# A change to a kernel

A Trainium2 kernel in raw Bass. Each change is traced through the code before it is run; then its result is given, and at the end why.

## The inputs

From the reference program:

~~~python
D_MODEL = 1024
BATCH = 1
SEQ = 512
DEPTH = 2
N_META = 16
N_EVEN = (DEPTH + 1) // 2
N_ODD = DEPTH // 2
LRU_WIDTH = D_MODEL // 2
LRU_HEADS = 4
LRU_HEAD_DIM = LRU_WIDTH // LRU_HEADS
CONV_WIDTH = 4
LRU_C = 8.0
MLA_HEADS = 8
MLA_NOPE = 64
MLA_ROPE = 32
MLA_V = 64
MLA_Q_RANK = D_MODEL // 4
MLA_KV_RANK = D_MODEL // 8
ATTN_BLOCK = 128
EVEN_IN = 2 * LRU_WIDTH + MLA_Q_RANK + MLA_KV_RANK + MLA_ROPE
EVEN_MIX = LRU_WIDTH + MLA_HEADS * MLA_V
RET_HEADS = 4
RET_QK_DIM = D_MODEL // RET_HEADS
RET_V_DIM = 2 * RET_QK_DIM
RET_CHUNK = 128
RET_IN = 2 * RET_HEADS * RET_QK_DIM + 2 * RET_HEADS * RET_V_DIM
RET_MIX = RET_HEADS * RET_V_DIM
D_FF = 4 * D_MODEL
ROPE_BASE = 10000.0
DN_ALPHA = (2 * DEPTH) ** 0.25
DN_BETA = (8 * DEPTH) ** -0.25
EPS = 1e-5
NEG_INF = -1e30
N_MIXERS = 2
N_CONV_LAYERS = (DEPTH + N_MIXERS - 1) // N_MIXERS
N_ATTN_LAYERS = DEPTH // N_MIXERS
CONV_WIDTH_2 = 3
N_HEADS = 16
KV_LATENT = 128
N_IDX_HEADS = 8
IDX_DIM = 64
TOPK_MAX = 256
def setup_inputs(seed=0):
    out = dict(first_inputs(seed))
    for name, value in second_inputs(seed + 1).items():
        if name != "x":
            out[name + "_2"] = value
    return out
def setup_inputs(seed=0):
    import zlib
    import numpy as np
    out = dict(_drawn_inputs(seed))
    spreads = {}
    factors = {'ev_b_rg_a': 8.0,
     'ev_b_rg_x': 8.0,
     'ev_q_norm_g': 8.0,
     'ev_kv_norm_g': 8.0,
     'kv_norm_g_2': 8.0,
     'kidx_ln_g_2': 8.0,
     'kidx_ln_b_2': 8.0,
     'router_bg_2': 8.0,
     'router_be_2': 7.974}
    for name, (base, spread) in spreads.items():
        noise = np.random.default_rng([zlib.crc32(name.encode()), seed]).standard_normal(out[name].shape)
        drawn = base * np.exp(spread * noise) if base else spread * noise
        out[name] = __import__('jax').numpy.asarray(drawn.astype(out[name].dtype))
    for name, factor in factors.items():
        out[name] = (out[name] * factor).astype(out[name].dtype)
    return out
~~~

## The kernel

This version passes the check below. Parts that the changes do not touch are left out, as marked.

~~~python
import math
from contextlib import ExitStack, nullcontext
import numpy as np
import concourse.bass as bass
from concourse import mybir
F = mybir.dt.float32
FR = mybir.dt.float32r
U = mybir.dt.uint32
I = mybir.dt.int32
ALU = mybir.AluOpType
ACT = mybir.ActivationFunctionType
AX = mybir.AxisListType.X
# ... lines 13 to 19 left out
ARC = 17664
SPARE = 4112
TT = [(0, 128), (128, 128), (256, 128), (384, 128), (512, 16)]
# ... lines 23 to 35 left out
        self.at = {}
    def mark(self, *keys, by=1):
        self.n += by
        for k in keys:
            self.at[k] = self.n
        return self.sem, by
    def land(self, *keys):
        return self.mark(*keys, by=16)
# ... lines 44 to 61 left out
class Engine:
# ... lines 63 to 67 left out
    def wait_ge(self, sem, n):
        if not self.real or self.seen.get(sem.name, 0) >= n:
            return
        assert n > 0, sem.name
        self.e.wait_ge(sem, n)
        self.seen[sem.name] = n
# ... lines 74 to 95 left out
    def mset(self, o, v):
        return self.e.memset(o, v)
# ... lines 98 to 103 left out
    def dma(self, o, i):
        return self.e.dma_start(o, i)
# ... lines 106 to 125 left out
def program(nc, A, out):
    ctx = ExitStack()
    with ctx:
        def sb(name, shape, dt=F):
            return ctx.enter_context(nc.sbuf_tensor("sb_" + name, shape, dt))
        def signal(name):
            return Signal(ctx.enter_context(nc.semaphore("s_" + name)))
# ... lines 133 to 148 left out
        RTR = place("ret_r", ARC + SPARE, FR, 8448)
# ... lines 150 to 198 left out
        Xd = nc.dram_tensor("x_rows", (512, 1024), F, kind="Internal").ap()
        Yd = nc.dram_tensor("y_rows", (1024, 1024), F, kind="Internal").ap()
        Bd = nc.dram_tensor("bias_rows", (16, 640), F, kind="Internal").ap()
        ident_in, const_in, vrow_in, rope_in, gate_in, grow_in = (
# ... lines 203 to 210 stand in the diff
        tb_in = [signal(f"tb{i}_in") for i in range(4)]
        y_in = [signal(f"y{i}_in") for i in range(4)]
        y0_in = [signal(f"ya{i}_in") for i in range(4)]
        xg_in = [signal(f"xg{i}_in") for i in range(NG)]
        yy_out = [signal(f"yy{i}_out") for i in range(3)]
        lse_in = [signal(f"lse{i}_in") for i in range(2)]
        ovw_in, ovx_in, ovy_out = ([signal(f"{n}{l}") for l in range(2)] for n in ("ovw_in", "ovx_in", "ovy_out"))
        summed, turned, gated, normed, scored, weighed, ranked, upped, downed = (
            signal("pe_" + n) for n in
            ("summed", "turned", "gated", "normed", "scored", "weighed", "ranked", "upped", "downed"))
        act_emptied, dve_emptied = signal("act_emptied"), signal("dve_emptied")
        w_hi, w_lo, x_hi, x_lo = (signal(n) for n in ("w_hi", "w_lo", "x_hi", "x_lo"))
        dve_init, dve_lru, dve_ln, dve_soft, dve_rot, dve_ret, dve_rows, dve_dsa, dve_route, dve_moe = (
            signal("dve_" + n) for n in
            ("init", "lru", "ln", "soft", "rot", "ret", "rows", "dsa", "route", "moe"))
        act_lru, act_ln, act_soft, act_ret, act_rows, act_dsa, act_moe = (
            signal("act_" + n) for n in ("lru", "ln", "soft", "ret", "rows", "dsa", "moe"))
        pool_lru, pool_ln, pool_rot, pool_rows, pool_moe = (
            signal("pool_" + n) for n in ("lru", "ln", "rot", "rows", "moe"))
        ov_pe, ov_act, ov_dve, ov_pool = ([signal(f"ov_{n}{l}") for l in range(2)] for n in ("pe", "act", "dve", "pool"))
# ... lines 231 to 237 stand in the diff
        U_ = {}
        def emptied(e, key):
            if key in act_emptied:
                e.wait_ge(*act_emptied[key])
# ... lines 242 to 301 left out
        def load(e, n):
# ... lines 303 to 309 left out
            for s in srcs:
                c = s.shape[2]
                e.dma(v[:, :, at:at + c], s).then_inc(*slot_in[n % NSLOT].land(n))
# ... lines 313 to 326 left out
        def split_hi(e):
            p = e.part
            if p == len(PARTS):
                return
            e.part += 1
            e.wait_ge(*loaded(PARTS[p][0]))
            if p >= NWS:
                e.wait_ge(*summed["part", p - NWS])
            e.acp(halves_of(p)[0], part_view(p)).then_inc(*w_hi.mark(p))
        def split_lo(e):
            p = e.part
            if p == len(PARTS):
                return
            e.part += 1
            hi, lo = halves_of(p)
            e.wait_ge(*w_hi[p])
            e.tt(lo, part_view(p), hi.bitcast(F), ALU.subtract).then_inc(*w_lo.mark(p))
# ... lines 344 to 407 left out
        ar.at = 13740
        rb, onehot, lut = ar.take(16)[0:32], ar.take(2, 320)[0:32], ar.take(2, 320)[0:16]
        def start_sp(e):
            e.dma(ident, A["c_mats"][:, 0:128]).then_inc(*ident_in.land("all"))
            X = A["x"][0]
            e.dma(xt[0:16, 0, :], A["meta_tokens"]).then_inc(*x_in[0].land())
            e.dma(xt[16:128, 0, :], X[0:112, :]).then_inc(*x_in[0].land("all"))
            for i in range(1, 4):
                e.dma(xt[:, i, :], X[128 * i - 16:128 * i + 112, :]).then_inc(*x_in[i].land("all"))
            e.dma(xt[0:16, 4, :], X[496:512, :]).then_inc(*x_in[4].land("all"))
            for n in range(2):
                load(e, n)
            e.dma(cst[:, 128:768], A["c_mats"][:, 128:768]).then_inc(*const_in.land())
            e.dma(cst[:, 768:1024], A["c_onesn"]).then_inc(*const_in.land("all"))
            e.dma(rb, A["rel_bias_2"]).then_inc(*lut_in.land())
            e.dma(onehot, A["c_onehot"].rearrange("p (a b) -> p a b", a=2)).then_inc(*lut_in.land("all"))
# ... lines 424 to 437 left out
        def tables_pe(e, side):
# ... lines 439 to 442 left out
            e.wait_ge(*lut_in["all"])
# ... lines 444 to 446 left out
        def start_act(e):
            e.wait_ge(*dve_init["vrow"])
            r = 0
            for name, n in VROWS:
# ... lines 451 to 456 left out
                e.dma(vrow[r:r + n, :], src).then_inc(*vrow_in.land("all"))
# ... lines 458 to 474 left out
        def start_dve(e):
            e.mset(vrow[:, :], 0.0).then_inc(*dve_init.mark("vrow"))
            e.mset(eps5, 1e-5).then_inc(*dve_init.mark())
            e.mset(eps6, 1e-6).then_inc(*dve_init.mark("eps"))
            e.mset(tmpA[:, :, :], 0.0).then_inc(*dve_init.mark("tmp"))
            for f in range(8):
# ... lines 481 to 488 left out
                e.tt(HS[:, 1, f, :], hT[:, f, :], HS[:, 0, f, :].bitcast(F), ALU.subtract).then_inc(*x_lo.mark(("x", f)))
# ... lines 490 to 495 left out
        def start_pool(e):
# ... lines 497 to 499 left out
            for i, name in enumerate(GROWS[2:4]):
                e.dma(sm[:, 320 + 8 * i:328 + 8 * i], A[name][0].rearrange("(p o) -> p o", o=8)).then_inc(*grow_in.land())
# ... lines 502 to 506 left out
            e.dma(Bd.rearrange("h (a b) -> h a b", a=2), lut).then_inc(*lut_out.land("all"))
# ... lines 508 to 527 left out
        def gates_pe(e, side, c):
            e.wait_ge(*gate_in["all"])
            e.wait_ge(*dve_lru["conv", c])
            for g, vv in (("r", va), ("i", vx)):
# ... lines 532 to 534 left out
                t.then_inc(*gated.mark((g, c)))
        def rms_pe(e, side, what):
# ... lines 537 to 542 left out
            t.then_inc(*normed.mark(("rms", what)))
# ... lines 544 to 570 left out
        def gates_act(e, c):
            for g, dst, name in (("r", RG, "ev_b_rg_a"), ("i", IG, "ev_b_rg_x")):
                e.wait_ge(*gated[g, c])
# ... lines 574 to 581 left out
        def rms_act(e, what):
            _, n, _, root = RMS[what]
            e.wait_ge(*normed["rms", what])
            e.act(halves(root), whole(U_["rms", what], T1), ACT.Sqrt, scale=1.0 / n, bias=eps5).then_inc(
                *act_emptied.mark(("rms", what)))
        def even_act(e):
# ... lines 588 to 592 left out
            for m in range(4, 11):
# ... lines 594 to 600 left out
                if m == 9:
                    e.wait_ge(*lut_out["all"])
# ... lines 603 to 687 left out
        def even_pool(e):
            e.wait_ge(*turned["vt"])
            e.dma(C96[0:96, :], A["c_rope96"][0]).then_inc(*rope_in.land())
            e.dma(S96[0:96, :], A["c_rope96"][1]).then_inc(*rope_in.land("all"))
# ... lines 692 to 710 left out
        ar.at = 0
        KT = ar.take(8, T1)
        ar.at = base0
# ... lines 714 to 716 left out
        ar.at = base0 + 8 * T1
# ... lines 718 to 767 left out
        def mla_pe(e, units):
# ... lines 769 to 780 left out
            for step, x in mla_order():
# ... lines 782 to 850 left out
                if step == "o":
# ... lines 852 to 861 left out
                    for j in ((0,), (1, 4), (2, 3))[c]:
                        q0, jn = 128 * j, TT[j][1]
# ... lines 864 to 872 left out
        def mla_act(e):
            for step, x in mla_order():
# ... lines 875 to 909 left out
                if step == "l":
# ... lines 911 to 915 left out
                    for i in range(4):
                        h = 4 * x + i
                        e.dma(QH[96:97, h, :], LROW[i:i + 1, x, :]).then_inc(
                            *lse_in[x].land(*(range(4 * x, 4 * x + 4) if i == 3 else [])))
                if step == "t":
# ... lines 921 to 923 left out
                    if h >= 2:
                        e.wait_ge(*weighed["mla", 3 * h - 4])
# ... lines 926 to 934 left out
                if step == "e":
                    e.wait_ge(*weighed["mla", 6 * x + 5])
                    e.acp(halves(HS[:, 0, 4 + x, :]), whole(U_["o", x], T1)).then_inc(*x_hi.mark(("mix0", 4 + x)))
        def mla_dve(e):
            e.mset(sm[:, 100:260], 1.0).then_inc(*dve_soft.mark())
            e.wait_ge(*dve_soft.now)
            for step, x in mla_order():
                if step == "mix":
                    e.wait_ge(*x_hi["mix0", x])
                    e.tt(HS[:, 1, x, :], XC[:, x, :], HS[:, 0, x, :].bitcast(F), ALU.subtract).then_inc(
# ... lines 945 to 952 left out
                if step == "rot":
                    e.wait_ge(*dve_emptied["qturn", x])
                    e.wait_ge(*pool_rot["q", x])
                    e.tt(QH[0:96, x, :], QH[0:96, x, :], rots[x % 2], ALU.add).then_inc(*dve_soft.mark(("q", x)))
                if step == "s":
                    these = blocks_of(step, x)
                    e.wait_ge(*scored["mla", these[-1]])
# ... lines 960 to 976 left out
                if step == "t":
                    u = U_["t", x]
                    e.wait_ge(*scored["t", x])
# ... lines 980 to 987 left out
                if step == "e":
                    hi, lo = HS[:, 0, 4 + x, :], HS[:, 1, 4 + x, :]
                    e.wait_ge(*x_hi["mix0", 4 + x])
                    e.tt(halves(lo), whole(U_["o", x], T1), halves(hi).bitcast(F), ALU.subtract).then_inc(
                        *dve_emptied.mark(("o", x)))
        def more_rows_pool(e, g):
            k = KT[96:128, 4 * g:4 * g + 4, :]
            e.mset(k, 0.0).then_inc(*pool_rot.mark())
            e.wait_ge(*pool_rot.now)
            e.mset(k[0:1], 1.0).then_inc(*pool_rot.mark(("krows", g)))
            e.wait_ge(*pool_rot["krows", g])
        def mla_pool(e):
            for step, x in mla_order():
                if step == "turn":
                    e.wait_ge(*turned["qturn", x])
                    e.tt(QH[0:96, x, :], QH[0:96, x, :], C96[0:96, :], ALU.mult).then_inc(*pool_rot.mark(("q", x)))
                    if x == 1:
                        e.wait_ge(*pool_rot["q", 1])
# ... lines 1006 to 1073 left out
        def raw_dve(e, l, m):
# ... lines 1075 to 1077 left out
            if ks:
                o, v = raw_vectors(l, 1, ks)
                e.tt(o, v, raw_vectors(l, 0, ks)[0].bitcast(F), ALU.subtract).then_inc(
                    *x_lo.mark(("raw vectors", l, ks[0])))
            e.stt(raw_of(l, 1, m)[:, 0:T], of_norm(hT[:, m, :], l), vec(g + "_g", 8 * c + m),
                  raw_of(l, 0, m)[:, 0:T].bitcast(F), ALU.mult, ALU.subtract).then_inc(*x_lo.mark(("raw", l, m)))
# ... lines 1084 to 1099 left out
        def normed_act(e, key, at, o, fn, signal, mark):
            e.wait_ge(*dve_ln["z", key])
            e.act(o, o, fn, scale=-1.0, bias=raw_vector_of(at)[1]).then_inc(*signal.mark(mark))
# ... lines 1103 to 1123 left out
        def ln_stats_pe(e, l):
# ... lines 1125 to 1135 left out
            t.then_inc(*normed.mark(("mean", l)))
        def ln_root_pe(e, uc, l):
# ... lines 1138 to 1145 left out
            t.then_inc(*normed.mark(("rs", l)))
        def ln_hooks(e, units, l):
            return {2: lambda: ln_stats_pe(e, l), 4: lambda: ln_root_pe(e, units.take(e, ("rs", l)), l)}
        def ln_act(e, l, vectors, finish):
# ... lines 1150 to 1155 left out
            for x, what in zip(mean_rows(l), ("mean", "rs")):
                e.wait_ge(*normed[what, l])
# ... lines 1158 to 1178 left out
        def ln_dve(e, l, finish):
# ... lines 1180 to 1185 left out
            e.wait_ge(*normed["mean", l])
# ... lines 1187 to 1209 left out
            def lower(m):
                e.wait_ge(*x_hi["ln", l, m])
                e.stt(of_norm(HS[:, 1, m, :], l), of_norm(hT[:, m, :], l), vec(g + "_b", 8 * c + m),
                      of_norm(HS[:, 0, m, :], l).bitcast(F), ALU.add, ALU.subtract).then_inc(*x_lo.mark(("ln", l, m)))
# ... lines 1214 to 1307 left out
        def mlp_dve(e, l):
            T = span(2 * l)[1]
            for hf in range(2):
                for m in ups(hf):
# ... lines 1312 to 1317 left out
                    e.tt(BR[:, 1, i, 0:T], x, BR[:, 0, i, 0:T].bitcast(F), ALU.subtract).then_inc(
                        *x_lo.mark(("ff", l, hf, i)))
                for m in range(8):
                    out_splits(e, split_lo, m)
# ... lines 1322 to 1334 left out
        def out0_act(e):
            for m in range(8):
                split_hi(e)
# ... lines 1338 to 1340 left out
        def out0_dve(e):
            for m in range(8):
                split_lo(e)
# ... lines 1344 to 1350 left out
        def rows_of_ret(x, at, a, b):
            return x[:, at:at + a * b].rearrange("p (a b) -> p a b", a=a)
        YR = rows_of_ret(RT, 0, 16, T2)
        VTH, VTL = (rows_of_ret(RTR, at, 5, 512) for at in (8192, 10752))
        ST_AT = (0, 512, 912, 1184, 1328)
# ... lines 1356 to 1361 stand in the diff
        def upper_of_qk(i):
            return QH_[:, i, :] if i < 2 else KH_[:, i - 2, :]
        def qk_part(x, i):
            return late(x[:, i, :]) if i < 2 else x[:, i, :]
        vT = tmpA[:, 0:4, :]
# ... lines 1367 to 1375 left out
        def qk_copy(m):
            x, u = qk[:, qk_row(m), :], U_["od", m]
# ... lines 1378 to 1382 left out
        def ret_norm_pe(e, units, h):
            u = units.take(e, ("rms", h))
            e.wait_ge(*dve_ret["sq", h])
            e.mm(u[:, 0:T2], ones, late(ta0), True, True).then_inc(*normed.mark(("ret", h)))
        def ret_turn_pe(e, units, h, i):
            t0, tn = TT[i]
            u = units.take(e, ("vt", h, i))
            for f in range(4):
                emptied(e, ("od", 16 + 4 * h + f))
                t = e.tp(u[0:tn, 128 * f:128 * f + 128], vT[:, f, t0:t0 + tn], ident)
            t.then_inc(*turned.mark(("vt", h, i)))
        def ret_scores_pe(e, units, h, j):
            j0, jn = TT[j]
# ... lines 1396 to 1398 left out
            for k in range(2):
                o, kh, kl = u[0:jn, 0:T1 - a], KH_[:, k, j0:j0 + jn], QKL[:, 2 + k, j0:j0 + jn]
# ... lines 1401 to 1403 left out
            t.then_inc(*scored.mark(("ret", h, j)))
        def ret_pe(e, units):
            for h in range(4):
                q_cols, k_cols = ([c] for c in qk_cols(h))
                if h == 0:
                    dense_all(e, "od", q_cols, 8, raw_x(1, 16), T2, units, True, ln_hooks(e, units, 1), raw=True)
                    dense_all(e, "od", k_cols, 8, raw_x(1), T1, units, False, raw=True)
                else:
                    dense_all(e, "od", q_cols, 8, late_x(1), T2, units, False)
                    for n, m in enumerate(dense(e, "od", k_cols, 8, ln_x(1), T1, units, False)):
                        if n == 0:
                            ret_norm_pe(e, units, h - 1)
                dense_all(e, "od", vg_cols(h)[:2], 8, ln_x(1), T1, units, False)
                for n, m in enumerate(dense(e, "od", vg_cols(h)[2:], 8, late_x(1), T2, units, False)):
                    for i in ((0, 1, 2), (3, 4), (), ())[n]:
                        ret_turn_pe(e, units, h, i)
                    for j in ((), (0,), (1, 2, 3, 4), ())[n]:
                        ret_scores_pe(e, units, h, j)
                for f in range(4):
# ... lines 1423 to 1430 stand in the diff
                        e.mm(u[:, a - 16:T2], vh, ph, j == 0, False)
                        e.mm(u[:, a - 16:T2], vh, pl, False, False)
                        t = e.mm(u[:, a - 16:T2], vl, ph, False, j == 4)
                    t.then_inc(*weighed.mark(("ret", h, f)))
# ... lines 1435 to 1446 left out
        def mix1_of(k, half):
            return (HS, YS)[k // 8][:, half, k % 8, :]
# ... lines 1449 to 1456 left out
        def ret_scaled_act(e, h):
            e.wait_ge(*normed["ret", h])
            e.act(late(ta0), U_["rms", h][:, 0:T2], ACT.Sqrt, scale=1.0 / 512, bias=eps5).then_inc(
                *act_emptied.mark(("rms", h)))
        def ret_first(n):
            m = (0, 1, 8, 9)[n]
            return ("od", m), qk_half(qk[:, qk_row(m), :], m // 8), T2 if m < 8 else T1
# ... lines 1464 to 1472 left out
        def ret_act(e):
            def late_hi(ks):
                for k in ks:
                    e.wait_ge(*pool_rot["y", k // 4, k % 4])
                    e.acp(late(mix1_of(k, 0)), YR[:, k, :]).then_inc(*x_hi.mark(("mix1", k)))
            for h in range(4):
                for n, m in enumerate(tiles(qk_cols(h))):
                    if h > 0 or n >= 3:
                        split_hi(e)
# ... lines 1482 to 1484 left out
                    if h > 0 and m % 2:
                        e.wait_ge(*summed["od", m])
                        e.acp(*qk_copy(m)).then_inc(*act_emptied.mark(("od", m)))
                    if h > 0 and n == 0:
                        ret_squares_act(e, h - 1)
                    if h > 0 and n == 2:
                        ret_scaled_act(e, h - 1)
                split_hi(e)
                if h > 0:
# ... lines 1494 to 1500 stand in the diff
                        e.act(YR[:, m - 32, :], U_["od", m][:, 0:T2], ACT.Silu).then_inc(
                            *act_emptied.mark(("od", m)))
                    elif m % 2:
                        e.acp(halves(vT[:, m % 4, :]), whole(U_["od", m], T1)).then_inc(*act_emptied.mark(("od", m)))
                    if h == 0:
                        biased_act(e, 1, n)
                    for i in ((), (0, 1), (2, 3))[n] if n < 3 else ():
                        e.wait_ge(*dve_rot["rope", h, 2 * (i // 2)])
                        e.acp(upper_of_qk(i), qk_part(qk, i)).then_inc(*act_ret.mark(("upper", h, i)))
# ... lines 1510 to 1516 stand in the diff
                if h == 3:
                    late_hi(range(8))
                for f in range(4):
                    e.wait_ge(*weighed["ret", h, f])
# ... lines 1521 to 1523 left out
            split_hi(e)
            ret_scaled_act(e, 3)
            split_hi(e)
            late_hi(range(12, 13))
            split_hi(e)
            late_hi(range(13, 16))
            for m in range(8):
                two_first_splits(e, split_hi, m, 1)
# ... lines 1532 to 1548 left out
        def ret_dve(e):
            def late_lo(ks):
                for k in ks:
                    e.wait_ge(*x_hi["mix1", k])
                    e.tt(late(mix1_of(k, 1)), YR[:, k, :], late(mix1_of(k, 0)).bitcast(F), ALU.subtract).then_inc(
                        *x_lo.mark(("mix1", k)))
            for h in range(4):
                for n, m in enumerate(tiles(qk_cols(h))):
                    if h > 0 or n >= 3:
                        split_lo(e)
                    if h == 0 and n >= 2:
                        ret_first_dve(e, n)
                    if h > 0 and m % 2 == 0:
                        e.wait_ge(*summed["od", m])
                        e.cp(*qk_copy(m)).then_inc(*dve_emptied.mark(("od", m)))
# ... lines 1564 to 1568 left out
                split_lo(e)
                if h > 0:
                    for f in range(4):
                        e.wait_ge(*pool_rot["y", h - 1, f])
                e.wait_ge(*rot_in["all"])
                for z in (0, 2):
                    x1, x2, s, t0, t1 = (qk_half(x, z) for x in (qk[:, z, :], qk[:, z + 1, :], sR, ta0, ta1))
                    m = (2 * h if z == 0 else 8 + 2 * h)
                    emptied(e, ("od", m))
                    if z == 2:
                        e.wait_ge(*dve_rot["rope", h, 0])
# ... lines 1580 to 1585 stand in the diff
                    e.wait_ge(*pool_rot["x2", h, z])
                    e.tt(x2, x2, t0, ALU.add).then_inc(*dve_rot.mark(("rope", h, z)))
# ... lines 1588 to 1594 stand in the diff
                        e.cp(halves(vT[:, m % 4, :]), whole(U_["od", m], T1)).then_inc(*dve_emptied.mark(("od", m)))
                    for i in ((0, 1), (2, 3))[n - 2] if n in (2, 3) else ():
                        e.wait_ge(*act_ret["upper", h, i])
                        e.tt(qk_part(QKL, i), qk_part(qk, i), upper_of_qk(i).bitcast(F), ALU.subtract).then_inc(
                            *dve_rot.mark(("lower", h, i)))
                    for i in ((0, 1, 2), (3, 4), (), ())[n - 4] if n >= 4 else ():
                        tn = TT[i][1]
                        e.wait_ge(*act_ret["vt", h, i])
                        e.tt(VTL[0:tn, i, :], U_["vt", h, i][0:tn, 0:512], VTH[0:tn, i, :].bitcast(F),
                             ALU.subtract).then_inc(*dve_emptied.mark(("vt", h, i)))
                    js = ((), (0,), (1, 2, 3, 4), ())[n - 4] if n >= 4 else ()
                    for j in js:
                        j0, jn = TT[j]
                        a = max(j0, 16)
                        e.wait_ge(*scored["ret", h, j])
                        e.wait_ge(*decay_in[h])
                        e.stt(ret_weights(RT, 1, j), U_["s", h, j][0:jn, 0:T1 - a], 1.0 / 16.0, Dt[0:jn, a - j0:T1 - j0],
                              ALU.mult, ALU.mult).then_inc(*dve_emptied.mark(("s", h, j)))
                    for j in js:
                        e.wait_ge(*act_ret["p", h, j])
                        e.tt(ret_weights(RTR, 1, j), ret_weights(RT, 1, j), ret_weights(RTR, 0, j).bitcast(F),
# ... lines 1616 to 1619 left out
            split_lo(e)
            ret_root_dve(e, 3)
            split_lo(e)
            ret_scaled_dve(e, 3)
            late_lo(range(12, 13))
            split_lo(e)
            late_lo(range(13, 16))
            for m in range(8):
                two_first_splits(e, split_lo, m, 1)
# ... lines 1629 to 1634 left out
        def ret_pool(e):
            e.wait_ge(*summed[("w2", 0, 1), 7])
            e.dma(cR, A["c_ropeR"][0]).then_inc(*rot_in.land())
            e.dma(sR, A["c_ropeR"][1]).then_inc(*rot_in.land("all"))
            for h in range(4):
                if h > 0:
                    e.wait_ge(*dve_emptied["s", h - 1, 4])
                e.dma(Dt, A["c_decay"][h]).then_inc(*decay_in.land(h))
                if h > 0:
                    ret_scaled_pool(e, h - 1)
                e.wait_ge(*rot_in["all"])
                for z in (0, 2):
                    for i in range(2):
# ... lines 1648 to 1653 stand in the diff
            for f in range(4):
                y = YR[:, 4 * h + f, :]
                e.wait_ge(*dve_ret["o", h, f])
                e.wait_ge(*act_emptied["od", 32 + 4 * h + f])
                e.tt(y, y, late(vT[:, f, :]), ALU.mult).then_inc(*pool_rot.mark(("y", h, f)))
        ar = Arena()
        X = ar.take(4, 1024)
# ... lines 1661 to 1669 left out
        def rows_tile(m):
            return [X[:, :, 512 * h + 64 * m:512 * h + 64 * m + 64].rearrange("p t (a o) -> p t a o", o=4) for h in range(2)]
# ... lines 1672 to 1749 left out
        def bn(e, t, i):
            e.e.bn_stats(stats(t)[0][:, 6 * i:6 * i + 6], grid(X[:, t, 128 * i:128 * i + 1], (512, 2), (1, 128))).then_inc(*dve_rows.mark())
# ... lines 1752 to 1765 left out
        def centre_dve(e, t, key):
# ... lines 1767 to 1769 left out
            e.ts(X[:, t, :], X[:, t, :], mv[:, 0:1], rs, ALU.subtract, ALU.mult).then_inc(
                *dve_rows.mark(("centred", key, t)))
        def centre_act(e, t, key):
            st, mv, rs = stats(t)
            if t == 1:
                e.wait_ge(*dve_rows["shift", key, t])
                e.wait_ge(*turned["x", key, t, 7])
                e.act(X[:, t, :], X[:, t, :], ACT.Identity, scale=rs, bias=mv[:, 0:1]).then_inc(
                    *act_rows.mark(("centred", key, t)))
        def centred(key, t):
            return act_rows["centred", key, t] if t == 1 and key[1] == 0 else dve_rows["centred", key, t]
        def turn_pe(e, units, key):
            us = [units.take(e, ("bank", key, i)) for i in range(4)]
            for t in range(4):
                e.wait_ge(*centred(key, t))
# ... lines 1785 to 1806 left out
        def turn_dve(e, key, parts):
# ... lines 1808 to 1813 left out
            if parts:
                for f in range(8):
                    e.wait_ge(*x_hi["rows", f])
                    e.tt(HS[:, 1, f, 16:T1], xT(f), HS[:, 0, f, 16:T1].bitcast(F), ALU.subtract).then_inc(
                        *x_lo.mark(("rows", f)))
        def gb_rows(e, l):
            e.wait_ge(*wused(l, PLACES))
            for i in range(2):
                e.dma(GB[0:1, i, :], A[GROWS[i]][l:l + 1, :]).then_inc(*gb_in.land(l))
        def gb_pe(e, units, l):
            e.wait_ge(*gb_in[l])
# ... lines 1825 to 1899 left out
        def router_means_pe(e, l):
            e.wait_ge(*dve_route["sums", l])
            e.mm(router_means(), onesn, router_sums(), True, True).then_inc(*ranked.mark(("means", l)))
        def router_centre_dve(e, l):
            w, u = router_view(l), router_means()
            e.wait_ge(*ranked["means", l])
            e.cp(router_shift(), u[:, 72:144]).then_inc(*dve_route.mark(("shift sums", l)))
            e.tt(w, w, grid(u[:, 0:72], (0, 8), (1, 72)), ALU.subtract).then_inc(*dve_route.mark(("router", l)))
        def router_shift_dve(e, l):
            e.wait_ge(*bias_in[l])
# ... lines 1910 to 1912 left out
        def finish_sp(e, l):
            bb = bias_row()
            e.wait_ge(*summed[("proj", l), 0])
            e.dma(bb[:, 0:8], spread(A["router_bg_2"], 8 * l, 8)).then_inc(*bias_in.land())
            e.dma(bb[:, 8:72], spread(A["router_be_2"], 64 * l, 64)).then_inc(*bias_in.land(l))
        ar.at = base
# ... lines 1919 to 1945 left out
        def conv_act(e):
# ... lines 1947 to 1963 left out
            for t in range(4):
                e.wait_ge(*turned["rows", t, 1])
                e.act(dealt(X[:, t, :])[:, 64:128], in_order(U_["rows", t, 1][:, 0:512]), ACT.Identity, scale=ALPHA).then_inc(*act_emptied.mark(("rows", t, 1)))
            proj_act(e, 0, 8)
            finish_act(e, 0)
        def conv_dve(e):
            for m in CMS:
# ... lines 1971 to 1993 left out
                if m < 8:
# ... lines 1995 to 1998 left out
                    e.tt(YS[:, 1, m, 0:512], v, YS[:, 0, m, 0:512].bitcast(F), ALU.subtract).then_inc(
                        *x_lo.mark(("conv", m)))
            for t in range(4):
                e.wait_ge(*turned["rows", t, 0])
                e.ts(dealt(X[:, t, :])[:, 0:64], in_order(U_["rows", t, 0][:, 0:512]), ALPHA, None, ALU.mult).then_inc(*dve_emptied.mark(("rows", t, 0)))
            proj_dve(e, 0, 8)
            finish_dve(e, 0)
        def conv_pool(e):
            e.wait_ge(*summed[("w2", 1, 1), 7])
            e.mset(ub[:, :, 0:2], 0.0).then_inc(*pool_rows.mark("pad"))
        ar.at = base - 2048
# ... lines 2010 to 2044 left out
        def dsa_pe(e, units):
# ... lines 2046 to 2061 left out
            for i in range(1, 4):
# ... lines 2063 to 2065 left out
                for h in range(8):
                    p = 64 * (h % 2)
                    u = units.take(e, ("idx", i, h))
                    e.mm(u[:, 0:n], qi[p:p + 64, h // 2, 128 * i:128 * i + 128], kT[p:p + 64, 0:n], True,
                         True).then_inc(*scored.mark(("idx", i, h)))
# ... lines 2071 to 2075 left out
            for x in range(-5, 64):
# ... lines 2077 to 2091 left out
                if x >= 0:
# ... lines 2093 to 2099 left out
                    q.then_inc(*weighed.mark(("dsa", x)))
# ... lines 2101 to 2114 left out
        def dsa_act(e):
# ... lines 2116 to 2137 left out
            for i in range(1, 4):
                n = 128 * (i + 1)
                for h in range(8):
                    y = 8 * i + h
                    e.wait_ge(*scored["idx", i, h])
# ... lines 2143 to 2147 left out
            for x in range(-3, 64):
# ... lines 2149 to 2156 left out
                if 0 <= x + 1 < 64:
                    n = 128 * ((x + 1) % 4 + 1)
                    e.wait_ge(*turned["dp", x + 1])
                    if x + 1 >= 2:
                        e.wait_ge(*weighed["dsa", x - 1])
                    e.acp(PTd[:, (x + 1) % 2, 0:n], U_["dp", x + 1][:, 0:n]).then_inc(*act_emptied.mark(("dp", x + 1)))
                if x >= 0 and x % 4 == 3:
                    e.wait_ge(*weighed["dsa", x])
# ... lines 2165 to 2173 left out
        def dsa_dve(e):
            for t in range(4):
# ... lines 2176 to 2180 left out
                e.wait_ge(*norm_in["g"])
# ... lines 2182 to 2236 left out
            for x in range(-3, 64):
                if x in (0, 1):
                    split_lo(e)
                if x + 3 < 64:
# ... lines 2241 to 2244 left out
                    e.wait_ge(*scored["dsa", x + 3])
# ... lines 2246 to 2260 left out
            for k in range(16):
                e.wait_ge(*x_hi["dsa", k])
                H_ = (HS, YS)[k // 8]
                e.tt(H_[:, 1, k % 8, 0:512], oT[k], H_[:, 0, k % 8, 0:512].bitcast(F), ALU.subtract).then_inc(
# ... lines 2265 to 2267 left out
        def dsa_pool(e):
            for h in range(16):
                i = h % 4
                src = bass.AP(Bd.tensor, 640 * h, [[1, 128], [1, 512]])
                e.wait_ge(*lut_out["all"])
# ... lines 2273 to 2275 left out
                e.dma(TB[:, i, :], src).then_inc(*tb_in[i].land(h))
        def late_gb(e):
            e.wait_ge(*x_lo["dsa", 15])
            e.dma(GB2[:, 0, :], spread(A["ln2_g_2"], 0, 1024)).then_inc(*late_in.land())
            e.dma(GB2[:, 1, :], spread(A["ln2_b_2"], 0, 1024)).then_inc(*late_in.land("all"))
        def dsa_sp(e):
            e.wait_ge(*dve_rows["y1", (0, 1), 3])
            e.dma(G3[:, 0:128], spread(A["kv_norm_g_2"], 0, 128)).then_inc(*norm_in.land())
            e.dma(G3[:, 128:192], spread(A["kidx_ln_g_2"], 0, 64)).then_inc(*norm_in.land())
            e.dma(G3[:, 192:256], spread(A["kidx_ln_b_2"], 0, 64)).then_inc(*norm_in.land("g"))
        ar.at = base
# ... lines 2287 to 2292 left out
        ar.at = base
# ... lines 2294 to 2296 left out
        at = [0]
# ... lines 2298 to 2371 left out
        def moe_load(e, l, n):
# ... lines 2373 to 2380 left out
            elif i in (17, 18):
                e.wait_ge(*(wused(0, last_in(0, i)) if l == 1 else weighed["ret", 3, 3]))
# ... lines 2383 to 2394 left out
            e.dma(dst, src).then_inc(*wsignal(l, n).land(("moe", l, n)))
# ... lines 2396 to 2412 left out
        def last_rows(e):
            e.wait_ge(*pool_rows["x", 2, 3])
            for i in range(2):
                e.dma(GB[0:1, i, :], A[GROWS[2 + i]][1:2, :]).then_inc(*last_in_rows.land("all"))
# ... lines 2417 to 2429 left out
        def route_pe(e, units, l):
# ... lines 2431 to 2448 left out
            q.then_inc(*ranked.mark(("cum", l)))
# ... lines 2450 to 2452 left out
            q.then_inc(*ranked.mark(("idx", l)))
# ... lines 2454 to 2492 left out
        def moe_pe(e, units, l):
            route_pe(e, units, l)
            for x in range(-1, 65):
# ... lines 2496 to 2503 left out
                if 0 <= x < 64:
# ... lines 2505 to 2511 left out
                    a.then_inc(*upped.mark(("w1", l, x)))
                    b.then_inc(*upped.mark((l, x)))
                if x == 12:
                    gb_pe(e, units, l)
                if x == 3:
                    u = units.take(e, ("more idx", l))
                    index_mm(e, u, 16, Bk, [dve_route["more onehot", l]] * 2).then_inc(*ranked.mark(("more idx", l)))
                if x >= 1:
# ... lines 2520 to 2522 left out
                    e.wait_ge(*act_emptied["hT", l, d])
                    a, b = down_mm(e, units, ("y", l, d), hhT[:, d % 2], wplace(l, n).rearrange("p (o n) -> p o n", o=2))
                    a.then_inc(*downed.mark(("left", l, d)))
                    b.then_inc(*downed.mark((l, d)))
# ... lines 2527 to 2532 stand in the diff
            for c in range(8):
                e.wait_ge(*(dve_route["first", l, c] if c < 4 else dve_route["second", l]))
                e.act(EA[:, 64 * c:64 * c + 64], E_[:, 64 * c:64 * c + 64], ACT.Identity, scale=aid[:, c:c + 1]).then_inc(
                    *act_moe.mark(("ea", l)))
# ... lines 2537 to 2540 left out
            for x in range(-1, 65):
                if x >= 1:
                    d = x - 1
                    e.wait_ge(*turned["hT", l, d])
                    if d >= 2:
                        e.wait_ge(*downed[l, d - 2])
                    e.acp(hhT[:, d % 2], halves(U_["hT", l, d][:, 0:2 * CAP])).then_inc(*act_emptied.mark(("hT", l, d)))
                if 0 <= x < 64:
                    e.wait_ge(*upped["w1", l, x])
# ... lines 2550 to 2555 left out
                if x == 26:
                    for t in range(4):
                        e.wait_ge(*pool_rows["x", 2 * l, 3])
                        e.act(X[:, t, :], X[:, t, :], ACT.Identity, scale=ALPHA).then_inc(*act_moe.mark(("alpha", l)))
                if x >= 1:
                    d = x - 1
                    e.wait_ge(*downed["left", l, d])
# ... lines 2563 to 2571 left out
        def route_dve(e, l):
# ... lines 2573 to 2623 left out
            e.wait_ge(*ranked["cum", l])
# ... lines 2625 to 2637 left out
            e.wait_ge(*ranked["idx", l])
# ... lines 2639 to 2706 left out
        def moe_dve(e, l):
            e.wait_ge(*grow_in["all"])
            route_dve(e, l)
            for x in range(-1, 65):
                n = x + 1
                if n < 64:
                    e.wait_ge(*turned["xgT", l, n])
                    if n >= 2:
                        e.wait_ge(*upped[l, n - 2])
                    columns_dve(e, l, dve_moe, xgT[:, n % 2], U_["xgT", l, n]).then_inc(*dve_emptied.mark(("xgT", l, n)))
                if 0 <= x < 64:
                    d = hs[CAP:2 * CAP, x % 2, :]
                    e.wait_ge(*act_emptied["up", l, x])
                    e.wait_ge(*upped[l, x])
# ... lines 2721 to 2724 left out
                if x == 3:
                    e.wait_ge(*ranked["more idx", l])
# ... lines 2727 to 2730 left out
                if x >= 1:
                    d = x - 1
                    e.wait_ge(*downed[l, d])
# ... lines 2734 to 2738 left out
            e.mset(sm[:, 242:243], 0.0).then_inc(*dve_moe.mark(("end", l)))
        def gather(e, dst, b):
            return e.e.indirect_dma_start(dst, None, Xh, bass.IndirectOffsetOnAxis(ap=ig[:, b:b + 1], axis=0),
                                          bounds_check=1023, oob_is_err=False)
        def scatter(e, src, b):
            return e.e.indirect_dma_start(Yh, bass.IndirectOffsetOnAxis(ap=isc[:, b:b + 1], axis=0), src, None,
                                          bounds_check=2047, oob_is_err=False)
# ... lines 2746 to 2758 stand in the diff
            if l == 1:
                e.wait_ge(*dve_rows["scaled", 7])
            e.mset(xg[:, :, :], 0.0).then_inc(*pool_moe.mark())
# ... lines 2762 to 2767 stand in the diff
            for x in range(-1, 65):
                n = x + 1
                if n + NG < 64 and n < 64:
                    e.wait_ge(*turned["xgT", l, n])
                    gather(e, xg[:, n % NG, :], n + NG).then_inc(*xg_in[n % NG].land((l, n + NG)))
# ... lines 2773 to 2781 left out
            e.mset(sm[:, 241:242], 0.0).then_inc(*pool_moe.mark(("end", l)))
        def over_run(e, l, block):
# ... lines 2784 to 2786 left out
            with e.e.If(n > 0):
                e.wait_ge(*downed[l, 63])
# ... lines 2789 to 2799 left out
        def over_sp(e, l, j):
# ... lines 2801 to 2803 left out
            for c in range(3):
                W = EW[l][c][bass.ds(x, 1), :, :] if e.real else EW[l][c][0:1, :, :]
                i = e.dma(ovw[:, c, :], W.rearrange("a (p o) n -> (a p) (o n)", o=2 if c == 2 else 8))
# ... lines 2807 to 2841 left out
        def over_pool(e, l, j):
# ... lines 2843 to 2847 left out
            e.mset(sm[:, 240:241], 0.0).then_inc(*ov_pool[l].mark(("end", j)))
            e.wait_ge(*ov_pool[l]["end", j])
        def combine_act(e, l):
# ... lines 2851 to 2855 left out
            for t in range(4 if l else 3):
# ... lines 2857 to 2860 left out
                e.act(copy, X[:, t, :], ACT.Identity, scale=-1.0 / 1024, acc=less).then_inc(*act_rows.mark())
                e.wait_ge(*act_rows.now)
                e.act(copy, X[:, t, :], ACT.Square, bias=less, acc=var).then_inc(*act_rows.mark())
# ... lines 2864 to 2867 left out
        def combine_dve(e, l, last):
# ... lines 2869 to 2881 left out
            def close(t):
# ... lines 2883 to 2895 left out
                else:
                    e.ts(x, x, mv[:, 0:1], rs, op, ALU.mult).then_inc(*dve_rows.mark(("centred", key, t)))
# ... lines 2898 to 2915 left out
        def combine_sp(e, l):
            e.wait_ge(*pool_moe["end", l])
            e.wait_ge(*dve_moe["end", l])
            e.wait_ge(*downed[l, 63])
            for d in (61, 62, 63):
                e.wait_ge(*yy_out[d % 3][l, d])
            for t in range(4):
                e.dma(YL[t][0], Yd[128 * t:128 * t + 128, :]).then_inc(*y0_in[t].land(l))
                e.dma(YL[t][1], Yd[512 + 128 * t:640 + 128 * t, :]).then_inc(*y_in[t].land(l))
# ... lines 2925 to 2983 left out
        def sync(e):
# ... lines 2985 to 3003 left out
            for t in range(4):
                e.wait_ge(*dve_rows["out", t])
                e.dma(out[0, 128 * t:128 * t + 128, :], YL[t][0]).then_inc(*out_done.land("all"))
            e.wait_ge(*out_done["all"])
# ... lines 3008 to 3048 left out
        return (np.arange(T1, dtype=f)[None, :] * inv[:, None]).astype(f)
# ... lines 3050 to 3088 left out
~~~

## The check

Each version is built for the chip and then run in the instruction-level simulator with its race detector on. The run must end, and the outputs must be finite and agree with the reference within bounds. A version can fail by a data race, a semaphore race, a deadlock, NaN or inf, wrong values, a read of memory that it has not written, or a refusal by the build. The simulator fills memory that was never written with NaN and refuses most reads of bytes that still belong to an earlier tile. The race detector takes semaphore waits and drains, with what follows from them, as order. Queue order serves between TensorE's matmuls and transposes, except in the row-tile case below; on another engine it does not order a compute instruction's write after an earlier compute instruction's read, whatever the distance. It also counts as data races, when nothing orders them, two engines on one PSUM bank and 32-partition quadrant, reads included; two matmuls from different row tiles of one tiling mode into one bank and quadrant; and two Pool instructions in which different Q7 cores both read or both write the same 16 partitions, the cores being counted from each operand's start partition. A wait on an engine's compute instruction covers its earlier compute instructions. Most reads of SBUF or PSUM bytes last written under another tensor's name are refused, padding included.

## Change 1, to the kernel above

~~~diff
--- before.py
+++ after.py
@@ -203,8 +203,8 @@
             signal(n + "_in") for n in ("ident", "const", "vrow", "rope", "gate", "grow"))
         x_in = [signal(f"x{i}_in") for i in range(5)]
         late_in, last_in_rows = signal("late_in"), signal("last_in")
-        rot_in, decay_in, gb_in, bias_in, norm_in, rows_out, lut_in, lut_out, out_done = (
-            signal(n) for n in ("rot_in", "decay_in", "gb_in", "bias_in", "norm_in", "rows_out", "lut_in", "lut_out",
+        rot_in, decay_in, gb_in, bias_in, norm_in, rows_out, act_rows_out, lut_in, lut_out, out_done = (
+            signal(n) for n in ("rot_in", "decay_in", "gb_in", "bias_in", "norm_in", "rows_out", "act_rows_out", "lut_in", "lut_out",
                                "out_done"))
         slot_in = [signal(f"slot{i}_in") for i in range(NSLOT)]
         more_in = [signal(f"more{i}_in") for i in range(15)]
@@ -231,7 +231,7 @@
         every = [x for s in (slot_in, more_in, tb_in, y0_in, y_in, xg_in, yy_out, lse_in, x_in, ovw_in, ovx_in, ovy_out,
                              ov_pe, ov_act, ov_dve, ov_pool) for x in s]
         every += [late_in, last_in_rows, ident_in, const_in, vrow_in, rope_in, gate_in, grow_in, rot_in, decay_in, gb_in, bias_in, norm_in,
-                  rows_out, lut_in, lut_out, out_done, summed, turned, gated, normed, scored, weighed, ranked, upped, downed,
+                  rows_out, act_rows_out, lut_in, lut_out, out_done, summed, turned, gated, normed, scored, weighed, ranked, upped, downed,
                   act_emptied, dve_emptied, w_hi, w_lo, x_hi, x_lo, dve_init, dve_lru, dve_ln, dve_soft,
                   dve_rot, dve_ret, dve_rows, dve_dsa, dve_route, dve_moe, act_lru, act_ln, act_soft, act_ret, act_rows,
                   act_dsa, act_moe, pool_lru, pool_ln, pool_rot, pool_rows, pool_moe]
@@ -1356,6 +1356,8 @@
         Dt, cR, sR = (RT[:, at:at + T1] for at in (16000, 16528, 17056))
         qk, QKL = (rows_of_ret(x, 17584, 4, T1) for x in (RT, RTR))
         QH_, KH_ = rows_of_ret(RTR, 19696, 2, T2), rows_of_ret(RTR, 20720, 2, T1)
+        def last_weights(x, half):
+            return x[:, 13312 + 1344 * half + ST_AT[4]:13312 + 1344 * half + ST_AT[4] + 16]
         def ret_weights(x, half, j):
             n, at = T1 - max(TT[j][0], 16), 13312 + 1344 * half + ST_AT[j]
             return x[0:TT[j][1], at:at + n]
@@ -1423,8 +1425,8 @@
                     u = units.take(e, ("o", h, f))
                     for j, (j0, jn) in enumerate(TT):
                         a = max(j0, 16)
-                        vh, vl = (x[0:jn, j, 128 * f:128 * f + 128] for x in (VTH, VTL))
-                        ph, pl = (ret_weights(RTR, half, j) for half in range(2))
+                        vh, vl = (x[:, j, 128 * f:128 * f + 128] for x in (VTH, VTL))
+                        ph, pl = (last_weights(RTR, half) if j == 4 else ret_weights(RTR, half, j) for half in range(2))
                         if f == 0:
                             emptied(e, ("vt", h, j))
                             e.wait_ge(*dve_ret["p", h, j])
@@ -1494,7 +1496,7 @@
                     for f in range(4):
                         e.wait_ge(*pool_rot["y", h - 1, f])
                 for n, m in enumerate(tiles(vg_cols(h))):
-                    if n > 0 and (h > 0 or n < 7):
+                    if n > 0 and (h > 0 or n < 4):
                         split_hi(e)
                     e.wait_ge(*summed["od", m])
                     if m >= 32:
@@ -1510,7 +1512,11 @@
                     for i in ((0, 1, 2), (3, 4), (), ())[n - 4] if n >= 4 else ():
                         tn = TT[i][1]
                         e.wait_ge(*turned["vt", h, i])
+                        if i == 4:
+                            e.wait_ge(*pool_rot["zeros"])
                         e.acp(VTH[0:tn, i, :], U_["vt", h, i][0:tn, 0:512]).then_inc(*act_ret.mark(("vt", h, i)))
+                    if h == 0 and 4 <= n < 7:
+                        split_hi(e)
                     for j in ((), (0,), (1, 2, 3, 4), ())[n - 4] if n >= 4 else ():
                         e.wait_ge(*dve_emptied["s", h, j])
                         e.acp(ret_weights(RTR, 0, j), ret_weights(RT, 1, j)).then_inc(*act_ret.mark(("p", h, j)))
@@ -1580,6 +1586,8 @@
                     e.tt(t0, x1, s, ALU.mult).then_inc(*dve_rot.mark(("x1", h, z)))
                     emptied(e, ("od", m + 1))
                     e.tt(t1, x2, s, ALU.mult).then_inc(*dve_rot.mark(("x2", h, z)))
+                    if h == 0 and z == 2:
+                        split_lo(e)
                     e.wait_ge(*dve_rot["x2", h, z])
                     e.wait_ge(*pool_rot["x1", h, z])
                     e.tt(x1, x1, t1, ALU.subtract).then_inc(*dve_rot.mark())
@@ -1588,7 +1596,7 @@
                     if h > 0 and z == 0:
                         split_lo(e)
                 for n, m in enumerate(tiles(vg_cols(h))):
-                    if n > 1 if h > 0 else 0 < n < 7:
+                    if n > 1 if h > 0 else 1 < n < 7:
                         split_lo(e)
                     if m < 32 and m % 2 == 0:
                         e.wait_ge(*summed["od", m])
@@ -1648,6 +1656,12 @@
                         x, c = qk_half(qk[:, z + i, :], z), qk_half(cR, z)
                         e.wait_ge(*dve_rot[f"x{i + 1}", h, z])
                         e.tt(x, x, c, ALU.mult).then_inc(*pool_rot.mark((f"x{i + 1}", h, z)))
+                if h == 0:
+                    e.wait_ge(*summed["od", 9])
+                    for at in (8192 + 2048, 10752 + 2048):
+                        e.mset(RTR[:, at:at + 512], 0.0).then_inc(*pool_rot.mark())
+                    for half in range(2):
+                        e.mset(last_weights(RTR, half), 0.0).then_inc(*pool_rot.mark("zeros"))
             ret_scaled_pool(e, 3)
             sums_pool(e, ("out", 1), 2)
         def ret_scaled_pool(e, h):
@@ -2527,6 +2541,9 @@
             units.drain(e)
             over_run(e, l, over_pe)
         def moe_act(e, l):
+            for t in (1, 2):
+                e.wait_ge(*centred((l, 0), t))
+                e.dma(Xd[128 * t:128 * t + 128, :], X[:, t, :]).then_inc(*act_rows_out.land(l))
             for h in range(2):
                 e.wait_ge(*summed["logits", l, h])
                 e.acp(logits_half(h), U_["logits", l, h][0:72, 0:256]).then_inc(*act_emptied.mark(("logits", l, h)))
@@ -2746,13 +2763,14 @@
         def rows_pool(e, l, t):
             x = dealt(X[:, t, :])
             e.wait_ge(*rows_out[l])
+            e.wait_ge(*act_rows_out[l])
             e.wait_ge(*act_emptied["gb", l, 1])
             e.wait_ge(*turned["x", (l, 0), t, 7])
             e.tt(x, x, in_order(GB[:, 0, :]), ALU.mult).then_inc(*pool_rows.mark())
             e.wait_ge(*pool_rows.now)
             e.tt(x, x, in_order(GB[:, 1, :]), ALU.add).then_inc(*pool_rows.mark(("x", 2 * l, t)))
         def moe_pool(e, l):
-            for t in range(4):
+            for t in (0, 3):
                 e.wait_ge(*centred((l, 0), t))
                 e.dma(Xd[128 * t:128 * t + 128, :], X[:, t, :]).then_inc(*rows_out.land(l))
             e.wait_ge(*summed[("proj", l), 7])
@@ -2762,6 +2780,7 @@
             e.wait_ge(*pool_moe.now)
             e.wait_ge(*dve_route["ig", l])
             e.wait_ge(*rows_out[l])
+            e.wait_ge(*act_rows_out[l])
             for b in range(NG):
                 gather(e, xg[:, b, :], b).then_inc(*xg_in[b].land((l, b)))
             e.wait_ge(*dve_emptied["idx", l])
~~~

### Trace

1. The hunks in order.
 - A semaphore `act_rows_out` is added and listed in `every`.
 - `last_weights(x, half)`: all 128 partitions, 16 columns at 13312 + 1344·half + 1328.
 - `ret_pe`: `vh, vl` take all partitions, and `ph, pl` at j == 4 become `last_weights`.
 - `ret_act`, head 0: the splits at n = 4..6 move behind the `vt` copies, and i == 4 waits `pool_rot["zeros"]`.
 - `ret_dve`, head 0: one split moves from vg n = 1 into the rope at z == 2.
 - `ret_pool`, head 0: four memsets on RTR after `summed["od", 9]`.
 - `moe_act` takes the `Xd` DMAs of t = 1, 2; `moe_pool` keeps 0, 3; `rows_pool` and the first gathers also wait `act_rows_out[l]`.

2. Shapes of the new matmul. `TT[4]` is (512, 16), so a = 512 and the output is `u[:, 496:512]`, 16 columns. `last_weights` is [128, 16] and `VTH[:, 4, 128f:128f+128]` is [128, 128], so both contract 128 rows. For j = 0..3 jn is 128 already, so nothing changes there. The start flag is still j == 0 and the stop j == 4. With K = 128 every matmul in the group uses the full row height, which drops the small row tile at j = 4.

3. Do the memsets cover rows 16..127 of all four operands? VTH starts at 8192 with rows of 512, so row 4 is 10240..10752, which is `8192 + 2048`. VTL row 4 is 12800..13312, which is `10752 + 2048`. The weights at `ST_AT[4]` = 1328, 16 long, end at 1344, exactly the half. All four are written under RTR and read under RTR. Row j = 3 ends at 1184 + 144 = 1328, so its RT-named store leaves those columns alone. Among printed views, YR ends at 8192 and Dt starts at 16000; in the head loops nothing printed writes rows 16..127 of these bytes afterwards.

4. Are the zeros ordered against the real data in rows 0..15?
 - Act waits `pool_rot["zeros"]` before `VTH[0:16, 4]`. "zeros" is marked on both of the last two memsets, so the key holds the last count and covers the earlier ones.
 - DVE writes `VTL[0:16, 4]` after `act_ret["vt", h, 4]`, which follows that Act wait.
 - DVE's store to `ret_weights(RT, 1, 4)` is at n = 6, behind its n = 5 wait on the same Act mark; it shares bytes with half 1 of `last_weights`, and is ordered.
 - Act's `ret_weights(RTR, 0, 4)` is at n = 6, after its own wait at n = 5.
 - PE waits `emptied(("vt", h, 4))` and `dve_ret["p", h, 4]` at f == 0; both descend from Pool's zeros. Order holds by semaphores alone.

5. Does Pool write too early, over bytes still in use? The former first write of VTH came after `turned`; this one comes after `summed["od", 9]`. Od 9 is the second k tile of head 0, the last dense with `raw=True`; the vg tiles read `ln_x(1)` and `late_x(1)`. Layer 0's `("w2", 0, 1)` was waited for at the head of `ret_pool`. A PE reader of raw operands is therefore closed, and writers of those operands precede PE through `x_lo`. Where `raw_of` and the LayerNorm scratch lie is in left-out lines, so an overlap with a later Act or DVE reader cannot be shown.

6. Pool legality. Memsets go to SBUF, which GpSimd may write, and all start at partition 0, so each Q7 core serves its own 16 partitions and no two cores share a partition. A zero into float32r loses nothing in rounding.

7. Can the split moves deadlock? Head 0 had Act splits at qk n = 3, after the loop, and vg n = 1..6: eight. Now: the same first two, then n = 1, 2, 3 at the top and n = 4, 5, 6 late: eight. DVE: two, one in the rope, then n = 2..6: eight. The pairing is kept.

8. DVE's third split waits on Act's third, at the top of vg n = 1. Before it Act waits `summed["od", 16]` at n = 0. Does od 16 need that third part, or the rope's z = 2 result? Formerly DVE made this split after its own n = 0 wait on `summed["od", 16]`, so od 16 never needed it. PE's transposes and scores, which need `vT` and the rope, come only after the first g tile. `biased_act(e, 1, 0)` is unseen. No cycle is visible.

9. Act's late splits, numbers 6, 7, 8. Formerly number 6 preceded the wait on od 32; now it follows that wait and `turned["vt", 0, 0..2]`. Could od 32 need part 6? Later heads make 12 splits for 12 tiles, which suggests one part per tile. The head loops then make 8 + 36 = 44 splits and all 48 od tiles are summed before the three trailing splits, so at least four od parts were split beforehand. Number 1 is then at least od 16, number 5 od 32, number 6 od 33, number 7 od 34, number 8 od 35.

10. Each late split then comes ahead of the tile that needs it: number 6 after od 32 and its turns, before od 33; number 7 after od 33 and turns 3, 4; number 8 after od 34 and before the `p` copies of j = 1..4, so PE's od 35 is not held by those. DVE at n = 4 waits number 6, whose turns need only `vT` from n ≤ 3. At n = 5 it waits number 7, which needs turns 3, 4 and the zeros; Pool finished these without any vg work. At n = 6, Act reaches number 8 without DVE's `s` results of j = 1..4. The chain advances. The granularity of `PARTS` is left out, so this count is an inference.

11. The Act DMAs. `centred((l, 0), 1)` is Act's own mark, explicitly waited for; t = 2 is DVE's. Two DMAs each add 16, so `act_rows_out[0]` is 32 and `[1]` is 64; `rows_out` likewise. Two in-flight DMAs share a semaphore, and the Trainium skill's DMA page warns that partial counts can mislead; here the wait is on the total, when both have fully landed. DMAs from ACT are ordinary hardware-generated ones.

12. Who overwrites X or reads `Xd`? `rows_pool` waits for both signals before its in-place multiply, and Act's x == 26 scaling waits on `pool_rows`. The first gathers wait for both, and later gathers follow on Pool. Layer 1's Act writes to `Xd` follow centring of layer 1, which follows layer 0's gathers through PE and the combine, so the counts of l = 1 cannot meet a wait of l = 0. A left-out user of `rows_out` cannot be judged.

13. Weighing. No printed line yields a certain fault. The riskiest new access is Pool's early memset of RTR; against PE's raw reads `e.wait_ge(*summed["od", 9])` closes it, and against the real data `e.wait_ge(*pool_rot["zeros"])` does. Next is a hang through the moved splits, which the count in step 9 argues against. The forecast is a pass, with a data race on bytes of unseen owners as the main alternative.

Verdict before the run: it passes the check (chance of passing: 77 in 100).

### Result

The version was refused by the build.

~~~text
AssertionError: memset: ap has dtype dt.float32r, which MEMSET cannot write (the compiler back end fails NEFF generation with NCC_IXCG864, an ISA check); memset a float32 bitcast of the access pattern instead, ap.bitcast(dt.float32), which fills it with the constant's float32 bits (a float32r matmul truncates the low 12 mantissa bits of whatever the tile holds)
  line 3043, in _: pool(Engine(e, True))
  line 2997, in pool: ret_pool(e)
  line 1662, in ret_pool: e.mset(RTR[:, at:at + 512], 0.0).then_inc(*pool_rot.mark())
  line 97, in mset: return self.e.memset(o, v)
~~~

## Trying a fix

The message refuses a memset whose access pattern has dtype `float32r`. `RTR = place("ret_r", ARC + SPARE, FR, 8448)` gives the view dtype `FR`. The added loop in `ret_pool` passes `RTR[:, at:at + 512]` to `mset`, which hands it unchanged to `self.e.memset(o, v)`. Line 1662 of the failing version is that call, stopped at its first execution under `pool(Engine(e, True))`. Line 1664 has the same slip: `last_weights(RTR, half)` is only a slice, so it is `FR` too, though the build never reached it. Step 6 considered the engine, the partitions and the rounding, but not the dtype. A repair can fill the same bytes through a float32 pattern, still under RTR, because the matmuls read them there. Bitcasting at the two memsets does this; a bitcast inside `last_weights` would also change the matmul operands.

~~~diff
--- before.py
+++ after.py
@@ -1660,7 +1660,7 @@
                     e.wait_ge(*summed["od", 9])
                     for at in (8192 + 2048, 10752 + 2048):
-                        e.mset(RTR[:, at:at + 512], 0.0).then_inc(*pool_rot.mark())
+                        e.mset(RTR[:, at:at + 512].bitcast(F), 0.0).then_inc(*pool_rot.mark())
                     for half in range(2):
-                        e.mset(last_weights(RTR, half), 0.0).then_inc(*pool_rot.mark("zeros"))
+                        e.mset(last_weights(RTR, half).bitcast(F), 0.0).then_inc(*pool_rot.mark("zeros"))
             ret_scaled_pool(e, 3)
             sums_pool(e, ("out", 1), 2)
~~~

All four memsets now write float32, which the message itself recommends, and zero has the same bits in both dtypes. Shapes, addresses, the tensor name and every semaphore count stay as they were. The refusal hid the whole run, so the risks of the trace remain: a likely race of the early zeros with an unseen owner of those bytes, or a hang through the moved splits. The printed waits argue against both. Chance of passing: 75 in 100.

The patched version passed the check.

The run confirms that the float32 views lift the refusal, and that with them the early zeros, the moved splits and the new DMAs pass the simulator and its race detector; the patched version was not run on a chip. The patch cures the fault for the check. It gives up no overlap and no part of the change. No run tested a single hunk alone, and no other printed place shows the slip.

## Why change 1 failed

The rule that decides the case is the builder's: MEMSET cannot write an access pattern of dtype float32r. It is known here from the message. In the printed code, the dtype comes with the view and a slice keeps it, so only an explicit bitcast changes it. Before the change, the operands of RTR were written by copies and by elementwise instructions, so the rule was never met on them.

On a chip. The build refuses this version, so no program exists and nothing reaches a chip.

The trace in hindsight. Step 6 stopped short. Its sentences "Memsets go to SBUF, which GpSimd may write" and "A zero into float32r loses nothing in rounding." hold, but they do not make the memsets legal. The step checked memory, partitions and value. It also named the dtype, so the words "but not the dtype" in the section on the fix are too strong; what it did not ask is whether the instruction may write that dtype.

The printed code offered a hint, not the rule: no other printed `mset` is seen writing a buffer declared `FR`, and the printed elementwise reads of float32r halves bitcast them to `F`, as in `hi.bitcast(F)`. The memset rule had to be known.

Step 13 named the early memset of RTR as the riskiest access, but for its ordering. Its sentence "No printed line yields a certain fault" was false, since the printed `e.mset(RTR[:, at:at + 512], 0.0)` is refused by the build, and the forecast of a pass fell with it. The ordering of the zeros in step 4 and the count of splits in steps 7 to 10 were not contradicted, since the patched version passed with the same waits and moves.

To carry over. When a change adds a memset, look up the declared dtype of the buffer behind the slice: a memset of a float32r access pattern is refused by the builder. The message's remedy is to memset its float32 view, here `.bitcast(F)`, which fills it with the constant's float32 bits.
